# A change to a kernel

A Trainium2 kernel in raw Bass. Each change is traced through the code before it is run; then its result is given, and at the end why.

## The inputs

From the reference program:

~~~python
D_MODEL = 1024
BATCH = 1
SEQ = 512
DEPTH = 1
CHUNK = 64
Q_BLOCK = 128
ROPE_THETA = 500000.0
EPS = 1e-6
NEG = -1e30
MLA_HEADS = 8
MLA_Q_LORA = 384
MLA_KV_LORA = 256
MLA_NOPE = 64
MLA_ROPE = 32
MLA_V = 64
DSA_HEADS = 8
DSA_HEAD_DIM = 64
DSA_ROT = DSA_HEAD_DIM // 4
IDX_HEADS = 8
IDX_DIM = 64
IDX_ROT = IDX_DIM // 4
DSA_TOPK_MAX = 256
N_GROUPS = 8
EXPERTS_PER_GROUP = 4
N_EXPERTS = N_GROUPS * EXPERTS_PER_GROUP
EXPERT_FF = 256
TOPK_IN_GROUP = 2
IN_SIZES = (
    MLA_Q_LORA,
    MLA_KV_LORA,
    MLA_ROPE,
    DSA_HEADS * DSA_HEAD_DIM,
    DSA_HEADS * DSA_HEAD_DIM,
    DSA_HEADS * DSA_HEAD_DIM,
    IDX_HEADS * IDX_DIM,
    IDX_DIM,
    IDX_HEADS,
    D_MODEL,
    D_MODEL,
)
IN_WIDTH = sum(IN_SIZES)
DEPTH_2 = 2
HEAD_DIM = 128
ROT_DIM = HEAD_DIM // 4
DIL_PAIRS = ((128, 1), (512, 4), (2048, 16))
N_GROUPS_2 = len(DIL_PAIRS)
A_HEADS = D_MODEL // HEAD_DIM
A_WIDTH = A_HEADS * HEAD_DIM
A_QKV = N_GROUPS_2 * A_WIDTH
B_KEY = 128
B_VAL = 128
def setup_inputs(seed=0):
    out = dict(first_inputs(seed))
    for name, value in second_inputs(seed + 1).items():
        if name != "x":
            out[name + "_2"] = value
    return out
def setup_inputs(seed=0):
    import zlib
    import numpy as np
    out = dict(_drawn_inputs(seed))
    spreads = {}
    factors = {'mla_q_norm_g': 3.529,
     'mla_kv_norm_g': 2.89,
     'b_router_group': 4.009,
     'b_router_expert': 4.466,
     'q_gain_a_2': 8.0,
     'k_gain_a_2': 8.0,
     'mem_norm_gain_2': 8.0,
     'mem_q_gain_2': 8.0,
     'mem_k_gain_2': 8.0,
     'o_gain_b_2': 8.0}
    for name, (base, spread) in spreads.items():
        noise = np.random.default_rng([zlib.crc32(name.encode()), seed]).standard_normal(out[name].shape)
        drawn = base * np.exp(spread * noise) if base else spread * noise
        out[name] = __import__('jax').numpy.asarray(drawn.astype(out[name].dtype))
    for name, factor in factors.items():
        out[name] = (out[name] * factor).astype(out[name].dtype)
    return out
~~~

## The kernel

This version passes the check below. Parts that the changes do not touch are left out, as marked.

~~~python
from contextlib import ExitStack
import numpy as np
import concourse.bass as bass
from concourse import mybir
F32 = mybir.dt.float32
F32R = mybir.dt.float32r
I32 = mybir.dt.int32
ALU = mybir.AluOpType
ACT = mybir.ActivationFunctionType
AX = mybir.AxisListType
P = 128
T, D = 512, 1024
NT, KD = T // P, D // P
# ... lines 14 to 21 left out
TOPK = min(256, T // 4)
# ... lines 23 to 26 left out
MH = 4
HD = 128
C_CQ, C_CKV, C_KR, C_QB, C_KB, C_VB, C_QI, C_KI, C_WI, C_GA, C_GB = np.cumsum(
    [0, 384, 256, 32, 512, 512, 512, 512, 64, 8, 1024]).tolist()
def shape_constants():
    parts, at, n = [], {}, 0
    def add(name, a):
        nonlocal n
        a = np.ascontiguousarray(a, np.float32).reshape(P, -1)
        at[name] = (n, a.shape[1])
        parts.append(a)
        n += a.shape[1]
    p = np.arange(P)
    add("ident", np.eye(P))
    chunk_mask = np.where((p[None, :] // 64) <= (p[:, None] // 64), 0.0, NEG)
    add("cmask", np.concatenate([np.zeros((P, 384)), chunk_mask], 1))
    pos = (np.arange(NT)[None, :] * P + p[:, None]).astype(np.float32)
    for name, rot in (("A", 32), ("B", 16)):
        half = rot // 2
        inv = np.float32(THETA) ** (-np.arange(half, dtype=np.float32) * np.float32(2.0) / np.float32(rot))
        ang = pos[:, :, None] * inv.astype(np.float32)[None, None, :]
# ... lines 48 to 53 stand in the diff
    add("iota_s", np.broadcast_to(np.arange(P), (P, P)))
    add("empty", 513 + p[:, None])
    add("tok1", pos + 1)
    add("mod4", p[:, None] % 4 == p[None, 0:4])
    add("by4", np.concatenate([np.zeros((P, 96)), p[:, None] // 4 == p[None, 0:32], np.zeros((P, 96))], 1))
    moe_end = n
    dp = 4 * (p[:, None] - p[None, :])
    add("wmask", np.stack([np.where((dp + d >= 0) & (dp + d <= 128), 0.0, NEG)
                           for d in (3, 2, 1, 0, -1, -2, -3)], 1))
    add("dmask", np.stack([np.where(p[None, :] <= p[:, None], 0.0, NEG),
                           np.where((p[None, :] <= p[:, None]) & ((p[:, None] - p[None, :]) % 4 == 0), 0.0, NEG)], 1))
    inv2 = np.float32(THETA) ** (-np.arange(0, 32, 2, dtype=np.float32) / np.float32(32))
    add("inv2", np.broadcast_to(inv2, (P, 16)))
# ... lines 67 to 72 left out
    add("lmask", np.stack(levels, 1))
    sg = np.ones(T)
    sg[::64] = 0.0
    add("seg", np.broadcast_to(sg, (P, T)))
    return np.concatenate(parts, 1), at, (base_end, moe_end, dil_end, n)
CONST, CAT, (C_BASE, C_MOE, C_DIL, C_ALL) = shape_constants()
def build(nc, A, out):
    ctx = ExitStack()
    with ctx:
# ... lines 82 to 91 left out
        AT_hi = sb("AT_hi", [P, 12, T], F32R)
        AT_lo = sb("AT_lo", [P, 12, T], F32R)
# ... lines 94 to 98 left out
        pb = ctx.enter_context(nc.psum_tensor("pb", [P, 8, 512], F32))
        ACC = [pb[:, i, :] for i in range(4)]
        TP = [pb[:, 4 + i, :] for i in range(2)]
        SC = [pb[:, 6 + i, :] for i in range(2)]
        x_mid = nc.dram_tensor("x_mid", (T, D), F32, kind="Internal").ap()
        x_all = nc.dram_tensor("x_all", (T, D), F32, kind="Internal").ap()
        x_moe = nc.dram_tensor("x_moe", (T + P, D), F32, kind="Internal").ap()
        x_mid2 = nc.dram_tensor("x_mid2", (T, D), F32, kind="Internal").ap()
        top = [0]
        marks = {}
        def take(n, *shape, **kw):
# ... lines 110 to 112 left out
            return view(a, n, *shape)
        def view(a, n, *shape):
            v = arena[:, a:a + n]
            if len(shape) <= 1:
                return v
            names = "abcd"[:len(shape)]
            return v.rearrange("p (" + " ".join(names) + ") -> p " + " ".join(names),
                               **{k: m for k, m in zip(names, shape)})
        stat_at = [0]
        def stat(n):
            a = stat_at[0]
            stat_at[0] += n
            assert stat_at[0] <= 720
            return small[:, a:a + n]
        base0 = take(C_BASE)
        def const(name, where, first):
            a, n = CAT[name]
            return where[:, a - first:a - first + n]
# ... lines 131 to 136 stand in the diff
        g_moe = gains[:, 61:69]
        g_fin = gains[:, 53:61]
        g_mix, g_cq, g_ckv, g_ffn = gains[:, 0:8], gains[:, 8:11], gains[:, 11:13], gains[:, 13:21]
        g_n2 = [gains[:, 21:29], gains[:, 29:37]]
        g_mem = [gains[:, 37:45], gains[:, 45:53]]
        AT_mem_hi, AT_mem_lo = (a[:, 8:12, :].rearrange("p a b -> p (a b)").rearrange("p (k m) -> p k m", k=KD)
                                for a in (AT_hi, AT_lo))
        phase0 = top[0]
        pieces = []
        chunks = []
        CH = {}
        def chunk(name, srcs, n, at, k, per, nt=NT, mem=False, order=None, bank=0):
# ... lines 149 to 158 left out
            chunks.append(dict(first=first, count=k // per, n=n, at=at, per=per, nt=nt, mem=mem, bank=bank))
# ... lines 160 to 250 left out
        TPU, ntp = {}, [0]
        def tpu(name, n):
            TPU[name] = ntp[0]
            ntp[0] += n
        for name, n in (("n1", 8), ("cq", 3), ("ckv", 2), ("qa", 8), ("ka", 8), ("mla", 32), ("oa", 4),
                        ("qi", 4), ("ki", 1), ("qkb", 8), ("dsa", 32), ("ob", 4), ("y", 8), ("mem0", 8), ("h2", 8)):
# ... lines 257 to 294 left out
        tp_ready = S("tp_ready")
# ... lines 296 to 301 left out
        cqkv = view(phase0, 2688, NT, 672)
        top[0] = phase0 + 4096
        qk_tok = take(3072, NT, H8, 96)
        qaT = take(4096, H8, T)
        kaT = take(4096, H8, T)
# ... lines 307 to 309 left out
        att_pt = [work[:, 2048:2560], work[:, 2560:3072]]
        o_tok = qk_tok.rearrange("p a b c -> p (a b c)")[:, 0:2048].rearrange("p (t c) -> p t c", t=NT)
        ropetmp = work[:, 0:2048]
        a0 = phase0
        k_tok = view(a0, 2048, NT, 512)
        kidup = view(a0 + 2048, 512, NT, P)
        idx0 = view(a0 + 2688, 1024, NT, 256)
        v_tok = view(a0 + 4096, 2048, NT, 512)
        score = view(a0 + 6144, 1536, 3, 512)
        q_tok = view(a0 + 20480, 2048, NT, 512)
        idx1 = view(a0 + 22528, 1312, NT, 328)
        rope_b = [view(a0 + 23840 + 256 * t, 256) for t in range(3)] + [view(a0 + 3712, 256)]
# ... lines 322 to 328 stand in the diff
        gb = [view(a0 + 12576, 2048, NT, 512),
              view(a0 + 8480, 2048, NT, 512)]
        x1 = view(a0, 4096, NT, D)
        work2 = view(y_pos + 4096, 3072)
        assert y_pos + 4096 + 3072 <= n_arena
        s_sb2 = [work2[:, 512 * i:512 * i + 512] for i in range(2)]
        pt2 = [work2[:, 2048:2560], work2[:, 2560:3072]]
        rel = [work2[:, 0:512], work2[:, 512:1024]]
        tk = work2[:, 1024:1536]
        wi_s = stat(32).rearrange("p (t h) -> p t h", t=NT)
        max8 = stat(8)
        def norm_cols(n):
            return dict(ss=stat(n), ms=stat(n), rt=stat(n), rs=stat(n))
# ... lines 342 to 347 left out
        fin_ss, n2_ss, both_inv, both_rs, n2_rs, fin_tmp = stat(4), stat(4), stat(8), stat(8), stat(4), stat(4)
        sqrt_ready = stat(1)
        rs_perm = stat(4)
        rs_mod4 = stat(16).rearrange("p (t r) -> p t r", t=NT)
        far_at = stat_at[0]
        qk_n = norm_cols(12)
        q_rs = [stat(12).rearrange("p (t g) -> p t g", t=NT) for _ in range(2)]
        k_rs = stat(12).rearrange("p (t g) -> p t g", t=NT)
        gl_n = norm_cols(32)
        att_mx, att_nm, att_l, att_rl = stat(12), stat(4), stat(4), stat(4)
        LAST = [SC[0], SC[1], ACC[2], ACC[3]]
        w_slot = lambda buf, p, i: buf[:, i, 0:slot_cols(p)]
# ... lines 360 to 374 stand in the diff
        c_moe = take(C_MOE - C_BASE)
        before, iota_g, iota_s, empty, tok1, mod4, by4 = (const(k, c_moe, C_BASE) for k in ("before", "iota_g", "iota_s", "empty", "tok1",
                                                                                            "mod4", "by4"))
        h2T = take(4096, KD, T)
        gen_d = view(top[0], 2048, 2, D)
        gen_d_end = top[0] + 2048
        w_rt = take(KD * 40, KD, 40)
        b_rt = take(40)
        lg = take(NT * 40, NT, 40)
        rt = take(840)
        rankhot = take(NT * P, NT, P)
# ... lines 386 to 396 left out
        y_last = view(top[0], 1024)
# ... lines 398 to 404 left out
        def route(*shape):
            n = int(np.prod(shape))
# ... lines 407 to 410 left out
            return a if len(shape) == 1 else a.rearrange("p (" + " ".join(names) + ") -> p " + " ".join(names),
                                                         **dict(zip(names, shape)))
# ... lines 413 to 417 left out
        put = take(T)
        gen_at = top[0]
        gen_sil = take(1024, 2, T)
        gen_hid = take(1024, 2, T)
# ... lines 422 to 433 left out
        mem_at = a0 + 19712
        assert mem_at >= moe_top
        assert mem_at + 2304 + 2048 <= n_arena
        held = [view(at + 1024 * i, 1024) for at, n in ((mem_at + 2304, 2), (gen_at, 2), (big_at + 2048, 2)) for i in range(n)]
        memx = [view(mem_at, 2048, 2, D), take(2048, 2, D)]
        junkD = view(top[0], 1024)
        km_tok = [view(mem_at, 1024, 2, 512), take(1024, 2, 512)]
        vm = [view(mem_at + 1024, 1024, 2, 512), take(1024, 2, 512)]
        kmT = take(1024, MH, MEM)
        qm_tok = take(2048, NT, 512)
        qmT = take(2048, MH, T)
        mg = [view(mem_at + 2048, 256), take(256)]
# ... lines 446 to 455 left out
        c_dil = view(dil_at, C_DIL - C_MOE)
        wmask, dmask, inv2 = (const(k, c_dil, C_MOE) for k in ("wmask", "dmask", "inv2"))
        qkg = view(n_arena - 896, 768, 3, 2, P)
        cos2 = view(n_arena - 128, 64, NT, 16)
        sin2 = view(n_arena - 64, 64, NT, 16)
        rot = view(dil_at - 260, 260)
        top[0] = l2_0 + (C_DIL - C_MOE) + 896
        qT = take(3072, 2, 3, T)
        kT = take(3072, 2, 3, T)
# ... lines 465 to 475 left out
        n3x = view(phase0, 4096, NT, D)
        res2 = view(l2_0 + (C_DIL - C_MOE) + 896, 4096, NT, D)
# ... lines 478 to 480 left out
        lmask, seg = (const(k, c_gla, C_DIL) for k in ("lmask", "seg"))
# ... lines 482 to 491 left out
        lq = take(2048, 4, T)
        lk = take(2048, 4, T)
        lf = take(2048, 4, T)
        lv = take(2048, NT, 512)
        G64 = take(2048, 4, T)
        kq = [take(T) for _ in range(5)]
        res3 = view(at_lq + 2048, 4096, NT, D)
# ... lines 499 to 508 left out
        lAs = [view(lA_at, 2048, NT, T), lA]
        diags = [view(at, 2560, NT, 640)[:, :, 0:P] for at in (lA_at, at_ltok)]
# ... lines 511 to 515 left out
        def dil_unit(hd, r):
# ... lines 517 to 519 left out
            return dict(s=[(DS[0], q(0), kT[:, b, 0, :], wmask[:, (3 - r) * P:(7 - r) * P], sc(0)),
# ... lines 521 to 524 left out
        DS = [SC[0], SC[1][:, 0:P], SC[1][:, P:2 * P]]
        D_OUT = SC[1][:, 2 * P:3 * P]
# ... lines 527 to 546 left out
        def mem_pair(l, i):
            h, q = i // 2, 2 * (i % 2)
            return dict(q=[qmT[:, h, P * t:P * t + P] for t in (q, q + 1)], k=kmT[:, h, :],
                        scale=ns[f"qm{l}"]["rs"].rearrange("p (q h) -> p h q", h=MH)[:, h, q:q + 2],
# ... lines 551 to 569 left out
        def _(sp):
            for t in range(NT):
                sp.dma_start(xr[:, t, :], A["x"][0, t * P:t * P + P, :]).then_inc(S(f"x_in{t}"), 16)
            def load(p):
# ... lines 574 to 577 left out
                dst = raw_slot(p).rearrange("p (k n) -> p k n", k=per)
                share = 96 // len(loads)
                for c0, w, src in loads:
                    sp.dma_start(dst[:, :, c0:c0 + w], src).then_inc(raw_loaded(p)[0], share)
# ... lines 582 to 597 left out
        def wait_tp_read(eng, name, n):
            for par in range(2):
                last = max(u for u in range(TPU[name], TPU[name] + n) if u % 2 == par) if n > 1 or TPU[name] % 2 == par else None
# ... lines 601 to 614 left out
        def _(pool):
            chain = [0]
            def link(ins):
                chain[0] += 1
                ins.then_inc(S("pool_step"), 1)
                pool.wait_ge(S("pool_step"), chain[0])
            def rope(x1, x2, cos, sin, tmp, shape):
                n = int(np.prod(shape))
                v = [tmp[:, i * n:i * n + n].rearrange("p (t h c) -> p t h c", t=shape[0], h=shape[1]) for i in range(4)]
                bc = lambda a: a.unsqueeze(2).broadcast_to([P] + list(shape))
                c, s = bc(cos), bc(sin)
                pool.tensor_tensor(v[0], x1, c, ALU.mult)
                pool.tensor_tensor(v[1], x2, s, ALU.mult)
                pool.tensor_tensor(v[2], x2, c, ALU.mult)
                link(pool.tensor_tensor(v[3], x1, s, ALU.mult))
                pool.tensor_tensor(x1, v[0], v[1], ALU.subtract)
                return pool.tensor_tensor(x2, v[2], v[3], ALU.add)
# ... lines 632 to 637 stand in the diff
                for i, w in enumerate(("mem_q_gain_2", "mem_k_gain_2")):
                    pool.dma_start(mg[l][:, P * i:P * i + P], A[w][l:l + 1, :].broadcast_to([P, P])).then_inc(S(f"memx{l}"), 16)
            for t in range(NT):
                wait_read(pool, "cqkv1", t)
            kr = cqkv[:, :, 640:672].unsqueeze(2)
            rope(kr[:, :, :, 0:16], kr[:, :, :, 16:32], ropeA[0], ropeA[1], ropetmp[:, 1024:1280], (NT, 1, 16)
                 ).then_inc(S("kr_rot"), 1)
            for i in range(2):
                for t in range(NT):
                    wait_read(pool, f"uq{i}", t)
                q = qk_tok[:, :, 4 * i:4 * i + 4, :]
# ... lines 649 to 676 left out
            pool.dma_start(c_moe, A["const"][:, C_BASE:C_MOE]).then_inc(S("moe_in"), 16)
# ... lines 678 to 684 left out
            for i in range(2):
# ... lines 686 to 689 left out
                pool.dma_start(rows_of(x_moe[0:T])[:, :, half], x1[:, :, half]).then_inc(S("x_moe_in"), 16)
# ... lines 691 to 711 left out
            pool.dma_start(c_dil, A["const"][:, C_MOE:C_DIL]).then_inc(S("dil_in"), 16)
# ... lines 713 to 718 left out
            with pool.If(pool.value_load(flag[0:1, 0:1], min_val=0, max_val=T) > 0):
# ... lines 720 to 744 left out
            pool.dma_start(c_gla, A["const"][:, C_DIL:C_ALL]).then_inc(S("gla_in"), 16)
# ... lines 746 to 770 left out
        def _(act):
            his = [0]
            def feed(p):
# ... lines 774 to 778 left out
                act.activation(w_slot(whi, p, p % SPL), raw_slot(p), ACT.Copy).then_inc(hi_done, 1)
# ... lines 780 to 784 left out
            def evac(name, dst, func=ACT.Copy, scale=1.0, fed=False, rows=None, row_scale=None):
# ... lines 786 to 788 left out
                for t in range(chunks[j]["nt"]):
# ... lines 790 to 792 left out
                    d = dst(t)
# ... lines 794 to 797 left out
                    act.activation(d, src, func, scale=scale if row_scale is None else row_scale[:, t:t + 1]).then_inc(acc_free[bank], 1)
                if not fed:
                    after(j)
            def hi(name, i, dst, src, gain=None):
                act.wait_ge(tp_ready, TPU[name] + i + 1)
                act.activation(dst, src, ACT.Copy, scale=1.0 if gain is None else gain).then_inc(act_hi, 1)
            def tcopy(name, i, dst, src, scale=1.0):
                u = TPU[name] + i
                act.wait_ge(tp_ready, u + 1)
                act.activation(dst, src, ACT.Copy, scale=scale).then_inc(tp_free[u % 2], 1)
            def tb(name, i):
                return TP[(TPU[name] + i) % 2]
# ... lines 810 to 816 left out
            def memory_heads(l, tiles):
                U0 = AU[f"mat{l}"]
                def exponentials(i):
# ... lines 820 to 823 left out
                    for s, x in enumerate(pair(SC[U % 2])):
                        e = act.activation(pair(u["sb"])[s], x, ACT.Exp, bias=pair_nm[U % 2][:, s:s + 1], scale=u["scale"][:, s:s + 1],
                                           accum_out=pair_l[U % 2][:, s:s + 1])
                    e.then_inc(att_p, 1)
                def out_of_psum(i):
                    u, U, tu = mem_pair(l, i), U0 + i, TPU[f"mat{l}"] + i
                    act.wait_ge(att_o, U + 1)
                    act.wait_ge(att_r, U + 1)
                    for s in range(2):
                        o = act.activation(u["o"][s], TP[tu % 2][:, P * s:P * s + P], ACT.Copy, scale=pair_rl[U % 3][:, s:s + 1])
# ... lines 834 to 844 left out
            def attention_beside(name, unit, n, tiles, kept):
                U0 = AU[name]
                def out_of_psum(i):
                    u, U, tu = unit(i), U0 + i, TPU[name] + i
                    act.wait_ge(att_o, U + 1)
                    act.wait_ge(att_r, U + 1)
                    act.activation(u["o"], TP[tu % 2][:, 0:u["dv"]], ACT.Copy, scale=att_rl[:, U % 4:U % 4 + 1]
                                   ).then_inc(tp_free[tu % 2], 1)
                for i in range(n + 1):
                    if i < n:
                        u, U = unit(i), U0 + i
                        act.wait_ge(att_m, U + 1)
                        s = u["sb"][U % len(u["sb"])][:, 0:u["kw"]]
                        act.activation(s, s, ACT.Exp, bias=att_nm[:, U % 4:U % 4 + 1],
                                       accum_out=att_l[:, U % 4:U % 4 + 1]).then_inc(att_p, 1)
                    for ended, dst, at in kept:
                        if i in at:
                            t = at.index(i)
                            wait_acc(act, CH[ended], t)
                            act.activation(dst[:, t, :], ACC[t], ACT.Copy, scale=n1_rs[:, t:t + 1]).then_inc(acc_free[t], 1)
# ... lines 865 to 869 left out
            def head_norm(name, chunk, tok, nt, dst, sq):
# ... lines 871 to 875 left out
                root(name, dst)
# ... lines 877 to 882 left out
            def memory_hi(l, ks=range(KD)):
                for k in ks:
                    hi(f"mem{l}", k, AT_mem_hi[:, k, :], tb(f"mem{l}", k)[:, 0:MEM], g_mem[l][:, k:k + 1])
            def memory_stage(l):
                name = f"n{l + 2}"
                j = CH[f"mkv{l}1"]
                if l:
                    for k in range(KD):
                        hi(name, k, AT_hi[:, k, :], tb(name, k), g_n2[l][:, k:k + 1])
# ... lines 892 to 899 left out
                for t in range(NT):
                    wait_acc(act, j, t)
                    act.activation(qm_tok[:, t, :], ACC[t], ACT.Copy, scale=1.0 if l else rs_perm[:, t:t + 1]).then_inc(acc_free[t], 1)
                    for h in ((), (0,), (1,), (2, 3))[t]:
                        tcopy(f"km{l}", h, kmT[:, h, :], tb(f"km{l}", h)[:, 0:MEM])
# ... lines 905 to 908 left out
                for h in range(MH):
                    tcopy(f"qm{l}", h, qmT[:, h, :], tb(f"qm{l}", h))
                memory_heads(l, BESIDE_MEM[l])
            def gate_out(l, c, tmp):
                j = CH[f"gate{l}{THIRDS[l][c]}"]
                for t in range(NT):
# ... lines 915 to 918 left out
                    act.activation(tmp[n % len(tmp)], ACC[t][:, :], ACT.Silu, scale=rs_perm[:, t:t + 1]).then_inc(acc_free[t], 1)
            def gate_tanh(c, t):
# ... lines 921 to 923 left out
                act.activation(gate_tmp[c][t], ACC[t], ACT.Tanh, scale=0.5).then_inc(S("tanh"), 1)
            def gated_hi(l, c, ks=range(4)):
                if c == 1:
                    wait_used(act, f"gate{l}{THIRDS[l][2]}")
                for k in ks:
                    hi(f"y{l}{c}", k, AT_hi[:, (8 + 4 * c + k) % 12, :], tb(f"y{l}{c}", k))
            act.dma_start(base0, A["const"][:, 0:C_BASE]).then_inc(S("consts"), 16)
# ... lines 931 to 941 left out
            act.activation(gains[:, 0:61], SC[0][:, 0:61], ACT.Copy).then_inc(S("gains_ready"), 1)
            act.wait_ge(S("gains_ready"), 1)
            for k in range(KD):
                hi("n1", k, AT_hi[:, k, :], tb("n1", k), g_mix[:, k:k + 1])
# ... lines 946 to 961 left out
            for k in range(3):
                hi("cq", k, AT_hi[:, 8 + k, :], tb("cq", k), g_cq[:, k:k + 1])
# ... lines 964 to 974 left out
            for k in range(2):
                hi("ckv", k, AT_hi[:, 8 + k, :], tb("ckv", k), g_ckv[:, k:k + 1])
            evac("idx1", lambda t: idx1[:, t, :], rows="n1")
            evac("uv", lambda t: v_a[:, t, :], rows="ckv")
            for h in range(H8):
                tcopy("qa", h, qaT[0:96, h, :], tb("qa", h)[0:96, :])
            evac("uk", lambda t: qk_tok[:, t, :, 0:64], rows="ckv")
            for h in range(H8):
                tcopy("ka", h, kaT[0:96, h, :], tb("ka", h)[0:96, :])
                if h % 4 == 3:
                    feed(chunks[CH["qkvb0"]]["first"] + h // 4 + SPL)
            attention_beside("mla", mla_unit, 32, BESIDE_MLA,
                             (("qkvb0", q_tok, (8, 9, 10, 11)), ("qkvb1", k_tok, (28, 29, 31, 32))))
            j = CH["qkvb2"]
            for k in range(4):
                hi("oa", k, AT_hi[:, 8 + k, :], tb("oa", k))
            feed(chunks[j]["first"] + SPL)
# ... lines 992 to 1000 stand in the diff
                    wait_acc(act, j, i - 2)
                    act.activation(v_tok[:, i - 2, :], ACC[i - 2], ACT.Copy, scale=n1_rs[:, i - 2:i - 1]).then_inc(acc_free[i - 2], 1)
            after(j)
            for n in range(24):
                kw = P * (n // 8 + 2)
                act.wait_ge(S("idx_mm"), n + 1)
                if n >= 2:
                    act.wait_ge(S("idx_add"), n - 1)
                act.activation(rel[n % 2][:, 0:kw], SC[n % 2][:, 0:kw], ACT.Relu, scale=0.125).then_inc(S("idx_relu"), 1)
                if n:
                    nm, q, t = BESIDE_INDEX[n - 1]
                    if nm == "ga0" and q == 3:
                        wait_acc(act, CH["ga0"], t)
                        act.activation(y1[:, t, 0:512], ACC[t], ACT.Sigmoid, scale=n1_rs[:, t:t + 1]).then_inc(acc_free[t], 1)
# ... lines 1015 to 1018 left out
            for t in range(NT):
                wait_acc(act, j, t)
                act.activation(y1[:, t, 512:1024], ACC[t], ACT.Sigmoid, scale=n1_rs[:, t:t + 1]).then_inc(acc_free[t], 1)
# ... lines 1022 to 1027 left out
            for k in range(4):
                hi("ob", k, AT_hi[:, 8 + k, :], tb("ob", k))
                wait_acc(act, CH["gb1"], k)
                act.activation(gb[1][:, k, :], ACC[k], ACT.Copy, scale=n1_rs[:, k:k + 1]).then_inc(acc_free[k], 1)
# ... lines 1032 to 1039 left out
            for k in range(4):
                hi("y", k, AT_hi[:, k, :], tb("y", k))
            after(CH["ob1"])
            j = CH["out0"]
            for k in range(4, KD):
                hi("y", k, AT_hi[:, k, :], tb("y", k))
# ... lines 1046 to 1061 left out
            for k in range(4):
                tcopy("h2", k, h2T[:, k, :], tb("h2", k), g_ffn[:, k:k + 1])
# ... lines 1064 to 1066 left out
            for k in (4, 6):
                tcopy("h2", k, h2T[:, k, :], tb("h2", k), g_ffn[:, k:k + 1])
# ... lines 1069 to 1078 left out
            def gathered(g, i):
                act.wait_ge(tp_ready, TPU["moe"] + 2 * g + i + 1)
                for k in range(4):
                    r = act.activation(xg_hi[g % 2][:, 4 * i + k, :], tb("moe", 2 * g + i)[:, k * P:k * P + P], ACT.Copy,
                                       scale=g_moe[:, 4 * i + k:4 * i + k + 1])
                r.then_inc(act_hi, 1)
            def silu(n):
# ... lines 1086 to 1090 left out
                act.activation(sg_sb[n % 2], ACC[n % 2][:, 0:FF], ACT.Silu, scale=slot_rs[:, n // EPG:n // EPG + 1]).then_inc(S("silu"), 1)
            def hidden_hi(n):
                act.wait_ge(S("hd_t"), n + 1)
                act.activation(hd_hi[n % 2], SC[n % 2][:, 0:FF], ACT.Copy).then_inc(S("hd_hi"), 1)
# ... lines 1095 to 1097 left out
            for n in range(NEXP):
# ... lines 1099 to 1103 left out
                if n == NEXP - 2:
                    tcopy("put", 0, put, tb("put", 0))
# ... lines 1106 to 1117 left out
            act.activation(y_last[:, 0:512], ACC[2], ACT.Copy).then_inc(S("y_last"), 1)
            feeds("dn", NEXP - 1, (1,))
            act.wait_ge(S("flag_in"), 1)
            with act.If(act.value_load(flag[0:1, 0:1], min_val=0, max_val=T) > 0):
                for k in range(KD):
                    act.wait_ge(S("gen_t"), k + 1)
                    act.activation(h2T[:, k, :], TP[k % 2], ACT.Copy, scale=g_ffn[:, k:k + 1]).then_inc(S("gen_h"), 1)
# ... lines 1125 to 1141 left out
            for k in range(KD):
                hi("n2", k, AT_hi[:, k, :], tb("n2", k), g_n2[0][:, k:k + 1])
# ... lines 1144 to 1147 left out
                if k == 5:
                    for t in range(2):
                        wait_acc(act, j, t)
                        act.activation(vm[0][:, t, :], ACC[t], ACT.Copy).then_inc(acc_free[t], 1)
# ... lines 1152 to 1159 left out
            for hd in range(9):
                for i in range(12):
                    step, r = attention_step(i)
                    if hd:
# ... lines 1164 to 1169 left out
                        elif step == "output":
                            act.wait_ge(att_o, U + 1)
                            act.wait_ge(att_r, U + 1)
                            act.activation(u["o"], D_OUT, ACT.Copy, scale=att_rl[:, U % 4:U % 4 + 1]).then_inc(att_done, 1)
# ... lines 1174 to 1185 left out
                    if q == 3:
                        for t in range(NT):
                            wait_acc(act, j, t)
                            if nm == "v":
                                act.activation(v2[:, hd % 2, t, :], ACC[t][:, 0:384], ACT.Copy, scale=rs_perm[:, t:t + 1]).then_inc(acc_free[t], 1)
                            else:
                                if t >= 2 or n:
                                    act.wait_ge(S("qk_red"), NT * n + t - 1)
                                act.activation(sqs[t % 2], ACC[t][:, 0:384], ACT.Square, scale=rs_perm[:, t:t + 1]).then_inc(S("qk_sq"), 1)
                    name, dst = (f"dq_{hd}", qT) if i == 6 else (f"dk_{hd}", kT)
                    if i in (6, 10):
                        for g in (0, 1):
                            tcopy(name, g, dst[:, hd % 2, g, :], tb(name, g))
# ... lines 1199 to 1203 left out
                    if i in (6, 10):
                        tcopy(name, 2, dst[:, hd % 2, 2, :], tb(name, 2))
# ... lines 1206 to 1228 left out
            act.activation(lb1, lbl[:, 1, :], ACT.Sigmoid, scale=-1.0).then_inc(S("lb_ready"), 1)
# ... lines 1230 to 1237 left out
            for hh in range(2):
# ... lines 1239 to 1245 left out
                for i in range(4):
                    u = TPU[f"fl{hh}"] + i
                    act.wait_ge(tp_ready, u + 1)
                    act.activation(lf[:, i, :], TP[u % 2], ACT.Sigmoid)
                    act.activation(lk[:, i, :], TP[u % 2], ACT.Sigmoid, scale=-1.0).then_inc(tp_free[u % 2], 1)
# ... lines 1251 to 1257 left out
                for i in range(4):
                    tcopy(f"ql{hh}", i, lq[:, i, :], tb(f"ql{hh}", i))
# ... lines 1260 to 1272 left out
                def head_out(H):
                    act.wait_ge(S("gl_o"), H + 1)
                    act.activation(mix[:, :, P * H:P * H + P], TP[H % 2].rearrange("p (t c) -> p t c", t=NT),
                                   ACT.Copy).then_inc(S("gl_od"), 1)
# ... lines 1277 to 1313 left out
        def _(dve):
            chain, los = [0], [0]
            def link(ins):
                chain[0] += 1
                ins.then_inc(S("dve_step"), 1)
                dve.wait_ge(S("dve_step"), chain[0])
# ... lines 1320 to 1333 left out
            def lo(name, i, dst, src, hi, gain=None):
                u = TPU[name] + i
                los[0] += 1
                dve.wait_ge(act_hi, los[0])
                if gain is None:
                    r = dve.tensor_tensor(dst, src, hi.bitcast(F32), ALU.subtract)
                else:
                    r = dve.scalar_tensor_tensor(dst, src, gain, hi.bitcast(F32), ALU.mult, ALU.subtract)
                r.then_inc(tp_free[u % 2], 1)
            def tb(name, i):
                return TP[(TPU[name] + i) % 2]
# ... lines 1345 to 1354 left out
            def row_norm(name, nt, width, rows, dst=None):
                dve.wait_ge(norm_ss, so_far(name, 1, nt))
                mean(name, ns[name], width)
                for t in range(nt):
                    dve.tensor_scalar((dst or rows)(t), rows(t), ns[name]["rs"][:, t:t + 1], None, ALU.mult
# ... lines 1360 to 1384 left out
            def memory_heads(l, tiles):
                U0 = AU[f"mat{l}"]
                def maxima(i):
                    u, U = mem_pair(l, i), U0 + i
                    dve.wait_ge(att_s, U + 1)
                    link(dve.tensor_reduce(pair_mx[U % 2], SC[U % 2].rearrange("p (u k) -> p u k", u=2), AX.X, ALU.max))
                    dve.scalar_tensor_tensor(pair_nm[U % 2], pair_mx[U % 2], -1.0, u["scale"], ALU.mult, ALU.mult).then_inc(att_m, 1)
                maxima(0)
                maxima(1)
                for i in range(8):
                    u, U, tu = mem_pair(l, i), U0 + i, TPU[f"mat{l}"] + i
# ... lines 1396 to 1399 left out
                    dve.wait_ge(tp_ready, tu + 1)
# ... lines 1401 to 1407 left out
            def attention_beside(name, unit, n, tiles, between):
                U0 = AU[name]
                def maxima(i):
                    u, U = unit(i), U0 + i
                    r, kw = U % 4, u["kw"]
                    nm, mx = att_nm[:, r:r + 1], att_mx[:, 3 * r:3 * r + 1]
                    dve.wait_ge(att_s, U + 1)
                    link(dve.tensor_tensor_reduce(u["sb"][U % len(u["sb"])][:, 0:kw], SC[U % 2][:, 0:kw], u["mask"], u["scale"],
# ... lines 1416 to 1418 left out
                for i in range(n):
                    u, U, tu = unit(i), U0 + i, TPU[name] + i
# ... lines 1421 to 1425 left out
                    dve.wait_ge(tp_ready, tu + 1)
                    dve.tensor_copy(pt[:, 0:u["kw"]], TP[tu % 2][:, 0:u["kw"]]).then_inc(att_c, 1)
# ... lines 1428 to 1434 left out
            def accumulate(name, dst, fed=0):
                j = CH[name]
                during(j, fed)
                for t in range(NT):
                    wait_acc(dve, j, t)
                    d = dst(t)
# ... lines 1441 to 1444 left out
            def memory_lo(l, ks=range(KD)):
                for k in ks:
                    lo(f"mem{l}", k, AT_mem_lo[:, k, :], tb(f"mem{l}", k)[:, 0:MEM], AT_mem_hi[:, k, :], g_mem[l][:, k:k + 1])
            def memory_stage(l):
                name = f"n{l + 2}"
                j = CH[f"mkv{l}1"]
                for k in range(KD) if l else ():
                    lo(name, k, AT_lo[:, k, :], tb(name, k), AT_hi[:, k, :], g_n2[l][:, k:k + 1])
# ... lines 1453 to 1477 left out
            def gated_lo(l, c, ks=range(4)):
                for k in ks:
                    r = (8 + 4 * c + k) % 12
                    lo(f"y{l}{c}", k, AT_lo[:, r, :], tb(f"y{l}{c}", k), AT_hi[:, r, :])
# ... lines 1482 to 1486 left out
            for k in range(KD):
                lo("n1", k, AT_lo[:, k, :], tb("n1", k), AT_hi[:, k, :], g_mix[:, k:k + 1])
# ... lines 1489 to 1494 left out
            for k in range(3):
                lo("cq", k, AT_lo[:, 8 + k, :], tb("cq", k), AT_hi[:, 8 + k, :], g_cq[:, k:k + 1])
# ... lines 1497 to 1504 left out
            for k in range(2):
                lo("ckv", k, AT_lo[:, 8 + k, :], tb("ckv", k), AT_hi[:, 8 + k, :], g_ckv[:, k:k + 1])
# ... lines 1507 to 1517 left out
            for k in range(4):
                lo("oa", k, AT_lo[:, 8 + k, :], tb("oa", k), AT_hi[:, 8 + k, :])
            flow("qkvb2")
            ROUNDS = TOPK // 8
            def top_rounds(first, count):
                for n in range(first, first + count):
                    qt, r = 1 + n // ROUNDS, n % ROUNDS
                    kw = P * (qt + 1)
                    sc, left = score[:, qt - 1, 0:kw], tk[:, 0:kw]
# ... lines 1527 to 1533 left out
            for n in range(24):
                qt, h = 1 + n // 8, n % 8
                kw = P * (qt + 1)
                sc, w = score[:, qt - 1, 0:kw], wi_s[:, qt, h:h + 1]
                dve.wait_ge(S("idx_relu"), n + 1)
                if h == 0:
                    dve.tensor_scalar(sc, rel[n % 2][:, 0:kw], w, None, ALU.mult).then_inc(S("idx_add"), 1)
                else:
                    dve.wait_ge(S("idx_add"), n)
                    dve.scalar_tensor_tensor(sc, rel[n % 2][:, 0:kw], w, sc, ALU.mult, ALU.add).then_inc(S("idx_add"), 1)
                if h == 7:
                    dve.wait_ge(S("idx_add"), n + 1)
                    link(dve.tensor_tensor(sc[:, kw - P:kw], sc[:, kw - P:kw], cmask[:, 384:512], ALU.add))
# ... lines 1547 to 1570 left out
            for k in range(4):
                lo("ob", k, AT_lo[:, 8 + k, :], tb("ob", k), AT_hi[:, 8 + k, :])
            def y_lo(ks):
                for k in ks:
                    lo("y", k, AT_lo[:, k, :], tb("y", k), AT_hi[:, k, :])
# ... lines 1576 to 1610 left out
            def h2_evac(k):
                u = TPU["h2"] + k
                dve.wait_ge(tp_ready, u + 1)
                dve.tensor_scalar(h2T[:, k, :], TP[u % 2], g_ffn[:, k:k + 1], None, ALU.mult).then_inc(tp_free[u % 2], 1)
            def gathered(g, i):
                u = TPU["moe"] + 2 * g + i
# ... lines 1617 to 1633 left out
            rt = SC[0][:, 0:NT * 40].rearrange("p (t c) -> p t c", t=NT)
# ... lines 1635 to 1650 left out
            link(dve.tensor_tensor(r_eq, SC[1][:, 0:NT * 8].rearrange("p (t c) -> p t c", t=NT), oneh, ALU.mult))
# ... lines 1652 to 1706 left out
            def hidden_lo(n):
                dve.wait_ge(S("hd_hi"), n + 1)
                dve.tensor_tensor(hd_lo[n % 2], SC[n % 2][:, 0:FF], hd_hi[n % 2].bitcast(F32), ALU.subtract
# ... lines 1710 to 1744 left out
            with dve.If(dve.value_load(flag[0:1, 0:1], min_val=0, max_val=T) > 0):
# ... lines 1746 to 1749 left out
                with dve.Fori(0, NGRP * EPG) as e:
# ... lines 1751 to 1753 left out
                    for i in range(2 * NT):
# ... lines 1755 to 1757 left out
                        dve.scalar_tensor_tensor(x, SC[i % 2], comb32[:, t, bass.ds(e, 1)], x, ALU.mult, ALU.add
# ... lines 1759 to 1773 left out
            for k in range(KD):
                lo("n2", k, AT_lo[:, k, :], tb("n2", k), AT_hi[:, k, :], g_n2[0][:, k:k + 1])
# ... lines 1776 to 1794 left out
            C3 = 2 * np.pi - C1 - C2
# ... lines 1796 to 1798 left out
            link(dve.tensor_scalar(rot_k, rot_a, 1 / (2 * np.pi), ROUND, ALU.mult, ALU.add))
# ... lines 1800 to 1804 left out
            dve.tensor_scalar(rot_c, rot_c, float(np.pi / 2), None, ALU.add).then_inc(S("rot_ang"), 1)
            dve.wait_ge(S("rs_mm"), 1)
            dve.tensor_copy(rs_perm, SC[0][:, 0:4]).then_inc(S("rs_perm"), 1)
            memory_stage(0)
            end_phase(dve, "DVE")
            def dil_probs(hd, r):
# ... lines 1811 to 1814 left out
                for k, w in ((0, 4 * P), (1, 2 * P)):
                    tu = TPU[f"da{r}_{hd - 1}"] + k
                    dve.wait_ge(tp_ready, tu + 1)
# ... lines 1818 to 1820 left out
            for hd in range(9):
                for i in range(12):
                    step, r = attention_step(i)
                    if hd:
# ... lines 1825 to 1828 left out
                        if step == "scores":
                            dve.wait_ge(att_s, U + 1)
                            at = 0
                            for g, (src, _, keys, mask, scale) in enumerate(u["s"]):
                                w = keys.shape[1]
                                ins = dve.tensor_tensor_reduce(d_s[:, at:at + w], src[:, 0:w], mask, scale, LOW,
# ... lines 1835 to 1853 left out
                    if q == 3 and nm != "v":
                        if n:
                            dve.wait_ge(tp_ready, TPU[f"dq_{hd}" if nm == "k" else f"dk_{hd - 1}"] + 3)
# ... lines 1857 to 1890 left out
            row_norm("n3", NT, D, lambda t: res2[:, t, :], dst=lambda t: n3x[:, t, :])
# ... lines 1892 to 1915 left out
            for hh in range(2):
# ... lines 1917 to 1952 left out
                def exponents(n):
# ... lines 1954 to 1958 left out
                    if half <= 64:
                        ref = halves(G64[:, h, :], half)[0][:, :, half - 1:half].broadcast_to([P, T // (2 * half), half])
# ... lines 1961 to 1963 left out
                    else:
                        by_seg = lambda a: a.rearrange("p n (j c) -> p n j c", c=64)
                        for d, src, f in ((d1, keys, far[half // 64 - 2]), (d2, late, far[half // 64 - 1])):
                            off = f[:, h, :].rearrange("p (n j) -> p n j", n=T // (2 * half)).unsqueeze(3)
                            off = off.broadcast_to([P, T // (2 * half), half // 64, 64])
                            r = dve.tensor_tensor(by_seg(d), by_seg(src), off, ALU.add)
                    r.then_inc(S("gl_e"), 1)
                def collect(m):
# ... lines 1972 to 1974 left out
                    src = four(SC[m % 2])
                    if m:
                        dve.wait_ge(S("gl_c"), m)
                    if i == 0:
                        mask = lmask[:, 7, :].bitcast(I32).unsqueeze(1).broadcast_to([P, NT, P])
                        dve.copy_predicated(diag, mask, src).then_inc(S("gl_c"), 1)
                    elif i <= 7:
                        half = 1 << i - 1
                        mask = halves(lmask[:, i - 1, :], half)[1].bitcast(I32).unsqueeze(1).broadcast_to([P, NT, 64 // half, half])
                        dve.copy_predicated(diag.rearrange("p t (n s c) -> p t n s c", s=2, c=half)[:, :, :, 1, :], mask,
                                            SC[m % 2][:, 0:256].rearrange("p (t n c) -> p t n c", t=NT, c=half)
# ... lines 1986 to 1989 left out
                    else:
                        dve.tensor_copy(lA[:, 0:2, 2 * P:4 * P], SC[m % 2].rearrange("p (s t) -> p s t", s=2)
# ... lines 1992 to 2044 left out
        def _(pe):
# ... lines 2046 to 2072 left out
            def project(name, operand=None):
                c = chunks[CH[name]]
                if isinstance(operand, str):
                    operand = range(TPU[operand], TPU[operand] + c["count"] * c["per"])
# ... lines 2077 to 2081 left out
            def transposes(name, i, blocks, place=None):
                u = TPU[name] + i
# ... lines 2084 to 2092 left out
                tr.then_inc(tp_ready, 1)
# ... lines 2094 to 2098 left out
            def memory_heads(l, tiles):
                name = f"mat{l}"
                U0 = AU[name]
                def scores(i):
# ... lines 2103 to 2105 left out
                    for q, dst in zip(u["q"], pair(SC[U % 2])):
                        mm = pe.matmul(dst, q, u["k"], start=True, stop=True)
# ... lines 2108 to 2112 left out
                def output(i):
                    u, U, tu = mem_pair(l, i), U0 + i, TPU[name] + i
# ... lines 2115 to 2131 left out
            def attention_beside(name, unit, n, tiles):
                U0 = AU[name]
                def scores(i):
# ... lines 2135 to 2137 left out
                    pe.matmul(SC[U % 2][:, 0:u["kw"]], u["q"], u["k"], start=True, stop=True).then_inc(att_s, 1)
                def probs_t(i):
# ... lines 2140 to 2142 left out
                    transposes(name, i, [s[:, P * b:P * b + P] for b in range(u["kw"] // P)])
                def output(i):
                    u, U, tu = unit(i), U0 + i, TPU[name] + i
                    pe.wait_ge(att_c, U + 1)
                    pt, nb = u["pt"][i % len(u["pt"])], u["kw"] // P
# ... lines 2148 to 2212 left out
            def ready(name, units):
                for k in units:
                    u = TPU[name] + k
# ... lines 2216 to 2222 left out
            pe.transpose(SC[0][:, 0:61], gain_rows[0:61, :], ident[0:61, 0:61]).then_inc(S("gains_t"), 1)
# ... lines 2224 to 2266 left out
            for s in range(17):
# ... lines 2268 to 2275 left out
                elif s < 9:
# ... lines 2277 to 2279 left out
                    if i < 4:
                        half = (idx0, idx1)[i // 2]
                        transposes("qi", i, [half[:, t, P * (i % 2):P * (i % 2) + P] for t in range(NT)])
                    else:
                        transposes("ki", 0, [kidup[:, t, :] for t in range(NT)])
                else:
                    i = s - 9
                    if i % 4 == 0:
                        pe.wait_ge(S("b_rot"), 2 + i // 4)
                    transposes("qkb", i, [(q_tok, k_tok)[i // 4][:, t, P * (i % 4):P * (i % 4) + P] for t in range(NT)])
            wait_tp_read(pe, "qi", 4)
# ... lines 2291 to 2301 stand in the diff
                project_tile(*tile)
            for name in ("oa0", "oa1"):
                project(name)
            pe.wait_ge(S("idx_relu"), 24)
            wait_tp_read(pe, "qkb", 8)
            attention_beside("dsa", dsa_unit, 32, BESIDE_DSA)
            wait_tp_read(pe, "dsa", 32)
            for k in range(4):
                transposes("ob", k, [o_tokb[:, t, P * k:P * k + P] for t in range(NT)])
            project("ob0", "ob")
            def y_t(k):
                pe.wait_ge(S("y_sum"), NT * (k // 4) + NT)
                transposes("y", k, [y1[:, t, P * k:P * k + P] for t in range(NT)])
            def y_ready(i):
                for u in (TPU["y"] + 2 * i, TPU["y"] + 2 * i + 1):
# ... lines 2317 to 2333 left out
            def route(ks):
                for k in ks:
                    u = TPU["h2"] + k
                    pe.wait_ge(tp_free[u % 2], u // 2 + 1)
                    for t in range(NT):
                        mm = pe.matmul(SC[0][:, 40 * t:40 * t + 40], h2T[:, k, t * P:t * P + P], w_rt[:, k, :],
# ... lines 2340 to 2363 left out
            pe.matmul(SC[1][:, 0:8 * NT], before, oneh, start=True, stop=False)
            for b in range(NT - 1):
                later = NT - 1 - b
                mm = pe.matmul(SC[1][:, 8 * (b + 1):8 * NT].rearrange("p (t c) -> p t c", t=later), ones,
# ... lines 2368 to 2384 left out
            def gate_up(n, qs):
                g, e = n // EPG, n % EPG
                for q in qs:
# ... lines 2388 to 2392 left out
                    if e == 0 and q % 2 == 0:
                        u = TPU["moe"] + 2 * g + q // 2
# ... lines 2395 to 2402 left out
            def hidden_t(n):
                pe.wait_ge(S("hid_done"), n + 1)
                for b in range(2):
                    tr = pe.transpose(SC[n % 2][:, b * P:b * P + P], hid_sb[n % 2][:, b * P:b * P + P], ident)
# ... lines 2407 to 2449 left out
            with pe.If(pe.value_load(flag[0:1, 0:1], min_val=0, max_val=T) > 0):
# ... lines 2451 to 2459 left out
                with pe.Fori(0, NGRP * EPG) as e:
# ... lines 2461 to 2468 left out
                    for i in range(2 * NT):
                        t, n = i // 2, i % 2
                        pe.wait_ge(S("gen_add"), e * 8 + (i + 1))
                        for f in range(2):
                            mm = pe.matmul(SC[i % 2], gen_hid[:, f, t * P:t * P + P], gen_d[:, f, 512 * n:512 * n + 512],
# ... lines 2474 to 2497 left out
            for i in range(4):
# ... lines 2499 to 2505 left out
                if i == 1:
                    pe.wait_ge(S("rs_mod4"), 1)
                    for t in range(NT):
                        mm = pe.matmul(SC[0][:, 0:4], by4[:, 96 - 32 * t:224 - 32 * t], rs_mod4[:, t, :], start=t == 0, stop=t == NT - 1)
# ... lines 2510 to 2512 left out
            for hd in range(9):
                for i in range(12):
                    step, r = attention_step(i)
                    if hd:
                        u = dil_unit(hd - 1, r)
                        U, name = u["U"], f"da{r}_{hd - 1}"
                        if step == "scores":
# ... lines 2520 to 2523 left out
                            for dst, q, k, _, _ in u["s"]:
                                mm = pe.matmul(dst[:, 0:k.shape[1]], q, k, start=True, stop=True)
# ... lines 2526 to 2570 left out
            for hh in range(2):
# ... lines 2572 to 2588 left out
                for h in range(4):
                    H = 4 * hh + h
                    for i in range(10):
# ... lines 2592 to 2610 left out
                        for c0, s, rhs in blocks:
                            dst = SC[m % 2][:, c0:c0 + int(np.prod(rhs.shape[1:]))]
                            if len(rhs.shape) == 3:
                                dst = dst.rearrange("p (n c) -> p n c", c=rhs.shape[2])
                            mm = pe.matmul(dst, tile(k, s), rhs, start=True, stop=True)
# ... lines 2616 to 2645 left out
def kernel(x, norm_mix_g, w_in, mla_q_norm_g, w_uq, mla_kv_norm_g, w_uk, w_uv, w_o_a, w_o_b, w_out,
# ... lines 2647 to 2652 left out
    arrays = dict(
# ... lines 2654 to 2661 left out
    arrays = {name: np.ascontiguousarray(a) for name, a in arrays.items()}
    arrays["const"] = CONST
# ... lines 2664 to 2666 left out
    out = nc.dram_tensor("out", (1, T, D), F32, kind="ExternalOutput").ap()
    build(nc, aps, out)
    return run_bass_kernel_spmd(nc, [arrays], core_ids=[0]).results[0]["out"]
~~~

## The check

Each version is built for the chip and then run in the instruction-level simulator with its race detector on. The run must end, and the outputs must be finite and agree with the reference within bounds. A version can fail by a data race, a semaphore race, a deadlock, NaN or inf, wrong values, a read of memory that it has not written, or a refusal by the build. The simulator fills memory that was never written with NaN and refuses most reads of bytes that still belong to an earlier tile. The race detector takes semaphore waits and drains, with what follows from them, as order. Queue order serves between TensorE's matmuls and transposes, except in the row-tile case below; on another engine it does not order a compute instruction's write after an earlier compute instruction's read, whatever the distance. It also counts as data races, when nothing orders them, two engines on one PSUM bank and 32-partition quadrant, reads included; two matmuls from different row tiles of one tiling mode into one bank and quadrant; and two Pool instructions in which different Q7 cores both read or both write the same 16 partitions, the cores being counted from each operand's start partition. A wait on an engine's compute instruction covers its earlier compute instructions. Most reads of SBUF or PSUM bytes last written under another tensor's name are refused, padding included.

## Change 1, to the kernel above

~~~diff
--- before.py
+++ after.py
@@ -48,6 +48,7 @@
         add("cos" + name, np.cos(ang))
         add("sin" + name, np.sin(ang))
     add("ones", np.ones((P, P)))
+    add("upper", np.stack([p < 64, p >= 64], 1))
     base_end = n
     add("before", (p[:, None] < p[None, :]).astype(np.float32))
     add("iota_g", np.broadcast_to(np.arange(8), (P, 8)))
@@ -131,6 +132,7 @@
         ident = const("ident", base0, 0)
         cmask = const("cmask", base0, 0)
         ones = const("ones", base0, 0)
+        upper = const("upper", base0, 0)
         ropeA = [const(k + "A", base0, 0).rearrange("p (t c) -> p t c", t=NT) for k in ("cos", "sin")]
         ropeB = [const(k + "B", base0, 0).rearrange("p (t c) -> p t c", t=NT) for k in ("cos", "sin")]
         gains = take(72)
@@ -322,7 +324,8 @@
         gain_rows = work[:, 2048:2176]
         qkbT = view(a0 + 8480, 4096, 8, T)
         qiT = view(a0 + 12576, 2048, 4, T)
-        kiT = view(a0 + 14624, 512)
+        kiT = [view(a0 + 14624, 512), view(a0 + 7680, 512)]
+        kbT = [qkbT[:, 4:8, :], view(a0 + 22528, 2048, 4, T)]
         o_tokb = k_tok
         y_pos = a0 + 8480 + 4096 + 2048 + 512
         y1 = view(y_pos, 4096, NT, D)
@@ -360,15 +363,14 @@
         def mla_unit(i):
             h, qt = i // NT, i % NT
             kw = P * (qt + 1)
-            return dict(q=qaT[0:96, h, qt * P:qt * P + P], k=kaT[0:96, h, 0:kw], mask=cmask[:, 512 - kw:512], scale=96 ** -0.5,
+            return dict(q=qaT[:, h, qt * P:qt * P + P], k=kaT[:, h, 0:kw], mask=cmask[:, 512 - kw:512], scale=96 ** -0.5,
                         kw=kw, v=[v_a[:, b, 64 * h:64 * h + 64] for b in range(qt + 1)],
                         dv=64, o=o_tok[:, qt, 64 * h:64 * h + 64], sb=att_s_sb, pt=att_pt)
         def dsa_unit(i):
             h, qt = i % H8, i // H8
             kw = P * (qt + 1)
-            r0 = 64 * (h % 2)
             mask = cmask[:, 384:512] if qt == 0 else score[:, qt - 1, 0:kw]
-            return dict(q=qkbT[r0:r0 + 64, h // 2, qt * P:qt * P + P], k=qkbT[r0:r0 + 64, 4 + h // 2, 0:kw], mask=mask, scale=0.125,
+            return dict(q=qkbT[:, h // 2, qt * P:qt * P + P], k=kbT[h % 2][:, h // 2, 0:kw], mask=mask, scale=0.125,
                         kw=kw, v=[v_tok[:, b, 64 * h:64 * h + 64] for b in range(qt + 1)],
                         dv=64, o=o_tokb[:, qt, 64 * h:64 * h + 64], sb=s_sb2, pt=pt2)
         top[0] = a0 + 4096
@@ -632,6 +634,8 @@
             with nc.allow_non_contiguous_dma(reason="gains as columns"):
                 pool.dma_start(g_moe.rearrange("p (q j) -> p q j", j=2),
                                A["norm_ffn_g"][0].rearrange("(q p j) -> p q j", p=P, j=2)).then_inc(S("g_moe_in"), 16)
+            link(pool.memset(qaT[96:P], 0.0))
+            link(pool.memset(kaT[96:P], 0.0))
             pool.wait_ge(S("consts"), 16)
             def load_memory(l):
                 pool.dma_start(memx[l], A["mem_2"][0].rearrange("(t p) d -> p t d", p=P)).then_inc(S(f"memx{l}"), 16)
@@ -992,9 +996,16 @@
             for i in range(4):
                 tcopy("qi", i, qiT[:, i, :], tb("qi", i))
             feed(chunks[j]["first"] + 1 + SPL)
-            tcopy("ki", 0, kiT, tb("ki", 0))
+            def key_pair(name, i, dst):
+                act.wait_ge(tp_ready, TPU[name] + i + 1)
+                act.activation(dst[0], tb(name, i), ACT.Copy, scale=upper[:, 0:1])
+                tcopy(name, i, dst[1], tb(name, i), upper[:, 1:2])
+            key_pair("ki", 0, kiT)
             for i in range(8):
-                tcopy("qkb", i, qkbT[:, i, :], tb("qkb", i))
+                if i < 4:
+                    tcopy("qkb", i, qkbT[:, i, :], tb("qkb", i))
+                else:
+                    key_pair("qkb", i, [a[:, i - 4, :] for a in kbT])
                 if i == 2:
                     feed(chunks[j]["first"] + 2 + SPL)
                 if 2 <= i < 2 + NT:
@@ -2291,11 +2302,10 @@
             wait_tp_read(pe, "ki", 1)
             for n in range(24):
                 qt, h = 1 + n // 8, n % 8
-                r0 = 64 * (h % 2)
                 kw = P * (qt + 1)
                 if n >= 2:
                     pe.wait_ge(S("idx_relu"), n - 1)
-                pe.matmul(SC[n % 2][:, 0:kw], qiT[r0:r0 + 64, h // 2, qt * P:qt * P + P], kiT[r0:r0 + 64, 0:kw],
+                pe.matmul(SC[n % 2][:, 0:kw], qiT[:, h // 2, qt * P:qt * P + P], kiT[h % 2][:, 0:kw],
                           start=True, stop=True).then_inc(S("idx_mm"), 1)
                 project_tile(*BESIDE_INDEX[n])
             for tile in GA[27:]:
~~~

### Trace

1. The hunks, in order.
- `add("upper", ...)`: two new constant columns before `base_end`; `C_BASE` grows by 2.
- `upper = const("upper", base0, 0)`: a [128, 2] view in `base0`.
- `kiT` becomes two buffers (a0+14624, a0+7680); `kbT` is `qkbT[:, 4:8, :]` plus a new view at a0+22528 of 2048 words.
- `mla_unit`: `q` and `k` span 128 partitions instead of 0:96.
- `dsa_unit`: `q` spans 128 partitions; `k` comes from `kbT[h % 2]`.
- Pool: two linked memsets zero `qaT[96:P]` and `kaT[96:P]`; `pool_step` gains 2.
- ScalarE: `key_pair` makes two masked copies of each key transpose out of `TP`.
- TensorE: the index matmuls use 128 partitions and `kiT[h % 2]`.

2. The constant. `np.stack([p < 64, p >= 64], 1)` is [128, 2], cast to fp32. Column 0 is 1 on partitions 0-63, column 1 on 64-127. It arrives with `act.dma_start(base0, A["const"][:, 0:C_BASE]).then_inc(S("consts"), 16)`. TensorE reads `ident` from the same DMA for its transposes, and `key_pair` waits on `tp_ready`, so the load is ordered before the scale is read. `phase0` and `a0` move by 2 words, and every view moves with them. `n_arena` is not printed, so the asserts against it cannot be summed.

3. The arithmetic. For head h = 0, `kbT[0][:, 0]` holds head 0 on rows 0-63 and zeros on 64-127; `qkbT[:, 0]` holds heads 0 and 1; the product over 128 rows is head 0's score. For h = 1, `kbT[1]` keeps rows 64-127, giving head 1. For h = 7, pair 3, upper half. `kidup` holds the index key twice, so `kiT[0]` and `kiT[1]` each keep one copy on the matching half. For MLA, rows 96-127 are zero in both operands if the memsets stand. The sums are unchanged.

4. `key_pair` semaphores. It waits `tp_ready >= u + 1`, issues one activation with no increment, then `tcopy`, which waits for the same value and increments `tp_free[u % 2]` once. The count per unit stays 1, and a wait on the second activation covers the first. Both PSUM reads come from one engine. `wait_tp_read(pe, "ki", 1)` and `wait_tp_read(pe, "qkb", 8)` therefore cover both destinations. A [128, 1] SBUF scale with `ACT.Copy` is a legal operand: the Trainium skill, ScalarE: Activation LUTs, allows scale as a per-partition pointer.

5. Addresses of `kiT[1]`. It spans a0+7680 to a0+8192. `score` ends at 6144 + 1536 = 7680 and `qkbT` starts at 8480, so no printed DSA buffer overlaps. The earlier occupant: `qk_tok` takes a0+4096..7168 and `qaT` a0+7168..11264, so this is head 1 of `qaT`. Is TensorE finished with it? The write follows `tp_ready` of the "ki" transpose, which TensorE issues after the MLA attention; ScalarE has copied the "oa" units by then. That wait covers the earlier MLA matmuls.

6. Addresses of `kbT[1]`. It spans a0+22528 to a0+24576. `idx1` is a0+22528..23840 (1312 words), and `rope_b` 0-2 are a0+23840, 24096, 24352, ending at 24608. So the new buffer overlays all of `idx1` and nearly all of three rope scratch areas. Unit i = 4 writes 22528..23040, i = 5 writes 23040..23552, i = 6 writes 23552..24064, i = 7 writes 24064..24576.

7. Who still reads `idx1`? TensorE transposes `idx1[:, t, 0:256]` in "qi" units 2 and 3, before the "qkb" units in its order, so `tp_ready` of unit 4 covers them. Columns 256:320 are the index key and 320:328 the weights. The key goes to `kidup`, read by the earlier "ki" transpose, so its producer finished first. The weights go to `wi_s`; the line that fills `wi_s` is left out. Token tile 0's weight columns sit at 22528 + 320 = 22848, inside unit 4. If Pool copies them before its `b_rot` increments, `pe.wait_ge(S("b_rot"), 2 + i // 4)` orders them; on VectorE a separate wait would be needed. The printed lines do not decide it.

8. Who still uses `rope_b`? Unit 4 is transposed only after `b_rot >= 3`, the highest printed value. The first value precedes "qi", 2 precedes q, 3 precedes k. The rope instructions that read and write the scratch are thus before that increment, provided 3 is the last rotation, which the two-step wait `2 + i // 4` indicates. The chain Pool, `b_rot`, transpose, `tp_ready`, ScalarE orders the overwrite in units 6 and 7.

9. Later users of a0+22528..24576. `y_pos` = a0+15136, `y1` ends at 19232, `work2` ends at 22304, so all lie below 22528. `gb` lies at 12576 and 8480. `mem_at` = a0+19712; `memx[0]` ends at 21760, `mg[0]` at 22016, and `held` starts at 22016 and does overlap, but belongs to the MoE phase after DSA, where the output projection has consumed the DSA results.

10. The memsets. `qaT[96:P]` starts at partition 96 with 32 partitions, SBUF, legal for GpSimd. The check counts Q7 cores from each operand's start partition. Both memsets use cores 0 and 1 on partitions 96-127, the same cores for the same partitions. Against neighbours: a later 128-partition Pool write reaches partitions 96-127 through cores 6 and 7. The Trainium skill, GPSIMD Engine Reference, warns that consecutive Pool instructions are no barrier between cores. `link` increments `pool_step` and waits for it after each memset, so everything after is ordered. Before them only the `g_moe` DMA is printed; line 632 region shows no compute instruction.

11. Do other engines touch those bytes early? The memsets cover a0+7168..15360 on partitions 96-127. The input `xr` is loaded at the start; `top[0] = phase0 + 4096` reserves 4096 words, the size of `xr`, with `cqkv` inside it, which points to `xr` lying below a0+4096; its definition is left out. `idx0`, `kidup`, `idx1` and `q_tok` lie outside the range. ScalarE writes only `qaT[0:96]` and `kaT[0:96]`, disjoint partitions.

12. Are the zeros ordered before TensorE reads them? Pool later ropes `kr` and increments `kr_rot`, and ropes `qk_tok` after `uq`; the "qa" and "ka" transposes depend on those rotations, which follow the links. The MLA scores come after those transposes. Later writers (`qkbT`, `qiT`, `kiT`) follow MLA. All views share `arena`, so no foreign tensor name is read.

13. Row tiles. All changed matmuls now use the full 128 rows, which removes row-tile pairs rather than adding them. No wait was removed.

14. Weighing. No printed line leads to a fault. The riskiest new access is ScalarE's write of `kbT[1]` over `idx1` and `rope_b`; `pe.wait_ge(S("b_rot"), 2 + i // 4)` followed by `act.wait_ge(tp_ready, ...)` closes it for the Pool and TensorE users. The unseen `wi_s` fill is the remaining risk, and it would show as a data race. The forecast is a pass.

Verdict before the run: it passes the check (chance of passing: 66 in 100).

### Result

The version passed the check. It also gave the right result on a Trainium2 chip.

## Why change 1 passed

A near version failed with a data race:

~~~text
RaceCondition: Serialization hazard (Pool instruction with Q7 core 0 writing SBUF partitions 96-111 then Pool instruction with Q7 core 6 writing SBUF partitions 96-111): the earlier instruction is Pool instruction #7 and engine Pool is only synchronized with Pool instructions through #4 when the current instruction issues; two Q7 cores both reading, or both writing, the same 16 SBUF partitions at the same time can corrupt data and hang the Pool engine (seen on trn2 hardware). Make the Pool engine wait for the earlier instruction's completion before it issues the current one.
Earlier instruction:
[cut]
~~~

From that version to this one:

~~~diff
--- before.py
+++ after.py
@@ -635,6 +635,6 @@
                 pool.dma_start(g_moe.rearrange("p (q j) -> p q j", j=2),
                                A["norm_ffn_g"][0].rearrange("(q p j) -> p q j", p=P, j=2)).then_inc(S("g_moe_in"), 16)
-            for a in (qaT, kaT):
-                pool.memset(a[96:P], 0.0)
+            link(pool.memset(qaT[96:P], 0.0))
+            link(pool.memset(kaT[96:P], 0.0))
             pool.wait_ge(S("consts"), 16)
             def load_memory(l):
~~~

The most fragile place is the pair of new Pool memsets on `qaT[96:P]` and `kaT[96:P]`. The check counts Q7 cores from an operand's start partition, so these writes put core 0 on partitions 96-111. A Pool instruction that starts at partition 0 reaches the same partitions through core 6.

The rule is in the check and the message: different cores must not both write the same 16 partitions without a wait. The near version issued `pool.memset(a[96:P], 0.0)` with no wait. Its message pairs core 0 of instruction #7 with core 6 of a later Pool instruction. The earlier is likely a memset; the later is likely `pool.tensor_tensor(v[0], x1, c, ALU.mult)` in the `kr` rope, which writes other bytes.

In the passing version, `link` increments `pool_step` on each memset and runs `pool.wait_ge(S("pool_step"), chain[0])`, so both finish before the rope issues.

The Trainium skill, GPSIMD Engine Reference, states that consecutive Pool instructions are no barrier between cores. The near version on a chip: not run. The overlay of `kbT[1]` on `idx1` and `rope_b` also held; `pe.wait_ge(S("b_rot"), 2 + i // 4)` is the printed guard.

The trace in hindsight. Step 10 decided it: it counted cores from partition 96 and closed the clash with `link`, the line whose absence fails the near version.

Step 2 overstates one point: `qkg`, `cos2` and `sin2` are placed from `n_arena`, not from `a0`, so the code does not show that every view moves with `a0`.

Steps 7, 8, 9, 11 and 12 rested on left-out lines or inference: the `wi_s` fill, 3 as the last `b_rot` value, the phase order before `held`, the place of `xr`, and the waits before the "qa" and "ka" transposes. The pass with the race detector on settles these doubts, and the `n_arena` asserts of step 2, for the check; the right result on the chip agrees with it.

To carry over. When a raw Bass change adds a Pool instruction whose operand starts at a partition other than 0, count its Q7 cores from that start and compare them with the cores of later Pool instructions on the same partitions. Where the cores differ and both instructions read or both write those partitions, check for a completion wait or an explicit drain between them, even if the bytes are disjoint.
